# A change to a kernel

A Trainium2 kernel in raw Bass. Each change is traced through the code before it is run; then its result is given, and at the end why.

## The inputs

From the reference program:

~~~python
D_MODEL = 1024
BATCH = 1
SEQ = 1024
DEPTH = 1
DN_HEAD_DIM = 128
DN_WIDTH = D_MODEL // 2
DN_HEADS = DN_WIDTH // DN_HEAD_DIM
SHORT_CONV = 4
GLA_VAL_DIM = 128
GLA_WIDTH = D_MODEL - DN_WIDTH
GLA_HEADS = GLA_WIDTH // GLA_VAL_DIM
GLA_KEY_DIM = GLA_VAL_DIM // 2
GLA_GATE_RANK = 16
GLA_TAU = 16.0
MIX_WIDTH = DN_WIDTH + GLA_WIDTH
IN_SPLITS = (DN_WIDTH, DN_WIDTH, DN_WIDTH, DN_WIDTH, DN_HEADS, DN_HEADS,
             GLA_HEADS * GLA_KEY_DIM, GLA_HEADS * GLA_KEY_DIM, GLA_WIDTH, GLA_WIDTH, GLA_GATE_RANK)
IN_WIDTH = sum(IN_SPLITS)
CHUNK = 64
D_FF = 2816
FFN_CONV = 3
ALPHA = (2.0 * DEPTH) ** 0.25
BETA_INIT = (8.0 * DEPTH) ** -0.25
EPS = 1e-6
_first_inputs = first_inputs
_narrow_inputs = first_inputs
N_ATTN_HEADS = 8
HEAD_DIM = 64
ATTN_WIDTH = N_ATTN_HEADS * HEAD_DIM
N_RG_BLOCKS = 8
RG_WIDTH = 512
RG_BLOCK = RG_WIDTH // N_RG_BLOCKS
MIX_WIDTH_2 = ATTN_WIDTH + RG_WIDTH
IN_COLS = 3 * ATTN_WIDTH + 2 * RG_WIDTH
BAND_BLOCK = 64
CONV_WIDTH = 4
def setup_inputs(seed=0):
    out = dict(first_inputs(seed))
    for name, value in second_inputs(seed + 1).items():
        if name != "x":
            out[name + "_2"] = value
    return out
def setup_inputs(seed=0):
    import zlib
    import numpy as np
    out = dict(_drawn_inputs(seed))
    spreads = {}
    factors = {'norm_mix_g_2': 2.737,
     'conv_b_2': 3.43,
     'rg_a_b_2': 8.0,
     'rg_x_b_2': 8.0,
     'norm_cross_g_2': 8.0,
     'norm_mem_g_2': 8.0,
     'norm_mlp_g_2': 8.0}
    for name, (base, spread) in spreads.items():
        noise = np.random.default_rng([zlib.crc32(name.encode()), seed]).standard_normal(out[name].shape)
        drawn = base * np.exp(spread * noise) if base else spread * noise
        out[name] = __import__('jax').numpy.asarray(drawn.astype(out[name].dtype))
    for name, factor in factors.items():
        out[name] = (out[name] * factor).astype(out[name].dtype)
    return out
~~~

## The kernel

This version passes the check below. Parts that the changes do not touch are left out, as marked.

~~~python
import math
from contextlib import ExitStack
import concourse.bass as bass
from concourse import mybir
F32 = mybir.dt.float32
F32R = mybir.dt.float32r
I32 = mybir.dt.int32
ALU = mybir.AluOpType
ACT = mybir.ActivationFunctionType
AX = mybir.AxisListType.X
P = 128
BANK = 512
D = 1024
KD = D // P
T = 1024
# ... lines 16 to 24 left out
TAU = 16.0
# ... lines 26 to 29 left out
DELTA_LAG = 9
# ... lines 31 to 59 left out
    def new(self, name, *key, step=1):
        sem = self.sem(name)
        self.total[name] += step
        assert (name, *key) not in self.seen, (name, *key)
        self.seen[(name, *key)] = key[0] + 1 if name.startswith("bank") else self.total[name]
        return sem, step
# ... lines 66 to 72 left out
    def wait_ge(self, name, *key):
        sem, value = self.signals.at(name, *key)
        if self.passed.get(name, 0) < value:
            self.passed[name] = value
            self.engine.wait_ge(sem, value)
    def new(self, name, *key, step=1):
        return self.signals.new(name, *key, step=step)
# ... lines 80 to 100 left out
def half(h):
    return slice(h * BANK, (h + 1) * BANK)
# ... lines 103 to 111 left out
def flat_rows(ap):
    while len(ap.shape) > 1:
# ... lines 114 to 116 left out
def projections(k, stage, w, c0, n_cols, split=False, scale=None):
    for c in range(n_cols // P):
        p = k.panel(stage, (c,), rows_of(w, 0, D, c0 + c * P, P), split, scale)
# ... lines 120 to 122 left out
def token_products(k, stage, w, c0, halves, n_k, n_tiles=NT, scale=None, split=False):
    for h in halves:
        for k0 in range(0, n_k, 2):
            rows = None if scale is None else (scale, h)
# ... lines 127 to 157 left out
def in_turn(steps, lag):
    out, at = [], [-lag * n for n in range(len(steps))]
    while any(at[n] < len(s) for n, s in enumerate(steps)):
        for n, s in enumerate(steps):
# ... lines 162 to 165 left out
DELTA_STEPS = (["decay", "rest", "scores", "begin"] + [f"{what}{lv}" for lv in range(1, 7) for what in ("left", "right")] +
# ... lines 167 to 170 left out
GLA_STEPS = ["scores", "values", "prep", "state0", "state1", "norm"]
# ... lines 172 to 178 left out
def spaced(steps):
    out, waiting = [], []
    for delay, step in steps:
# ... lines 182 to 190 left out
def ada_steps(k, part, ring):
    steps = []
    for n in range(2):
        for k2 in range(KD // 2):
# ... lines 195 to 200 left out
            steps.append((0, mult))
# ... lines 202 to 204 left out
        steps.append((1, lambda n=n: k.unit("ada_out", part, n)))
        steps.append((2, turn))
    return steps
def piece_steps(k, stage, w, c0, c, ring, after=(), halves=range(HALVES), split=False):
    steps, panel = [], []
    for h in halves:
        for q in range(4):
            def mult(h=h, q=q):
                if not panel:
                    panel.append(k.panel(stage, (c,), rows_of(w, 0, D, c0 + c * P, P), split))
                if q == 0:
                    k.banks.take((stage, c, h), ring)
                k.unit("piece", stage, c, h, q, panel[0], used=panel[0], last=(stage, c, h))
            steps.append((0, mult))
        steps.append((1, lambda h=h: k.unit("piece_out", stage, c, h)))
        for delay, name in after:
            steps.append((delay, lambda h=h, name=name: k.unit(name, c, h)))
    return steps
def unit_steps(k, c):
    def sums():
# ... lines 225 to 231 stand in the diff
    k.unit("positions")
    k.unit("x_load")
    k.unit("angles")
    for n in range(k.n_vt):
        k.banks.take(("vectors", n))
    k.unit("vectors")
    k.unit("condition")
    for n in range(NT):
        k.unit("moments", 0, n)
    turns = []
    for part in (SH_A, SC_A):
        for delay, step in ada_steps(k, part, tuple(range(8))):
            if delay == 2:
                turns.append(step)
            else:
                step()
        if part == SH_A:
# ... lines 249 to 251 left out
    for step in turns:
# ... lines 253 to 278 left out
            for n in range(4, NT):
                k.unit("ln0_resid", n)
    k.banks.take(("ab",))
    k.unit("decay_gates")
    for h in range(HALVES):
        for c in range(2):
            k.banks.take(("gate2", c, h))
        k.unit("gla_gates", h)
    k.unit("rg_params")
    token_products(k, "gv", w_in, O_GV, (0,), KD, split=True)
    k.unit("gla_start")
    gla_units = [("gla", 0, "prep")] + [("gla", n + (s == "prep"), s) for n in range(NT) for s in GLA_STEPS
                                        if (n, s) != (NT - 1, "prep")]
    dense = []
    for c in range(12):
        after = ((1, "ft_whole"), (4, "conv_silu")) if c == SPLIT_CHUNKS - 1 else ((4, "conv_silu"),)
        dense += piece_steps(k, "qkv", w_in, 0, c, (0, 1, 2, 3), after=after, split=c < SPLIT_CHUNKS)
        if c < 8:
# ... lines 297 to 305 stand in the diff
            k.unit("gla", n, s)
        done = max(done, upto)
    k.unit("delta_start")
    steps = in_turn([[("delta", n, s) for s in DELTA_STEPS] for n in range(NT)], DELTA_LAG)
    k.unit("gate_rows")
    fill = []
    for c, part in enumerate((GT_A, SH_F, SC_F, None)):
        fill += piece_steps(k, "z", w_in, O_Z, c, (6, 7))
        if part is not None:
            fill += ada_steps(k, part, (6, 7))
    for c in range(4):
        fill += piece_steps(k, "gg", w_in, O_GG, c, (6, 7), halves=(0,))
    fill, done = spaced(fill), 0
    for m, (_, n, s) in enumerate(steps):
        for what in delta_banks(s):
            k.banks.take(("delta", n, *what), (5,) if what == ("o",) else (0, 1, 2, 3, 4))
        k.unit("delta", n, s)
        upto = len(fill) * (m + 1) // len(steps)
        for more in fill[done:upto]:
            for step in more:
                step()
        done = upto
        if m == len(steps) // 2:
# ... lines 329 to 352 left out
    late = [step for steps in spaced(ada_steps(k, GT_F, (2, 3))) for step in steps]
# ... lines 354 to 373 left out
    for step in late:
# ... lines 375 to 377 left out
    for step in f3:
        step()
    for step in rows((6, 7)):
# ... lines 381 to 403 left out
        ps = [k.panel("down", (i, h), rows_of(w_down, i * 2 * P, 2 * P, h * BANK, BANK), True, (1, h)) for h in range(2)]
# ... lines 405 to 417 left out
    for step in feats("norm_mem", (0, 1), tuple(range(8))):
# ... lines 419 to 441 left out
    for step in ln_a[:2]:
        step()
    ck(1)
    for step in ln_a[2:]:
# ... lines 446 to 453 left out
    for step in ln_b[:2]:
        step()
    ck(3)
    for step in mix_a:
        step()
    for step in ln_b[2:]:
# ... lines 460 to 464 left out
    for step in mf_a:
# ... lines 466 to 468 left out
    for step in mix_b:
# ... lines 470 to 473 left out
    for step in mf_b:
# ... lines 475 to 504 left out
    k.steps = [(b, 2 * (b // 2) + s // 4, b % 2, s % 4) for b in range(4) for s in range(8)]
# ... lines 506 to 526 left out
    for t in range(len(k.steps)):
        if t + AHEAD < len(k.steps):
            score(t + AHEAD)
        if t + 1 < len(k.steps):
# ... lines 531 to 546 left out
    weigh(len(k.steps) - 1)
# ... lines 548 to 568 left out
    ps = [k.panel("cq", (c,), rows_of(d["w_cq_2"][0], 0, D, c * P, P), True) for c in range(CROSS)]
# ... lines 570 to 629 left out
        ps = first_in if i == 0 else [k.panel("mlp_in", (i, c), rows_of(w_mi, 0, D, (i * 4 + c) * P, P), True)
                                      for c in range(4)]
# ... lines 632 to 689 left out
def memory(k, nc, stack):
    names = {}
    def place(name, shape, dt=F32, at=None):
        nonlocal top
        size = 4
        for n in shape[1:]:
            size *= n
        size = -(-size // 32) * 32
        if at is None:
            at, top = top, top + size
        names[name] = names.get(name, 0) + 1
        unique = name if names[name] == 1 else f"{name}_{names[name]}"
        assert at + size <= limit, (name, at, size)
        return nc.alloc_sbuf_tensor_at(unique, list(shape), dt, offset=at)
    top, limit = 20608, 229344
    k.ident, k.ones, k.upper = (place(n, [P, P]) for n in ("ident", "ones", "upper"))
# ... lines 706 to 721 left out
    first_panel = top
    k.panels = [place(f"panel{n}", [P, D]) for n in range(SLOTS)]
    rows = top
    k.norm_rows = place("norm_rows", [P, 2, D])
    late = top
    k.gate_row = place("gate_row", [P, 2, D])
    k.masks, k.chunk_mask = place("masks", [P, 7, P]), place("chunk_mask", [P, P])
    start = top
    k.ft, k.mixed = place("ft", [P, KD, T]), place("mixed", [P, 8, T])
    after_ft = start + 4 * KD * T
    k.v_feat, k.g_v = place("v_feat", [P, 4, T]), place("g_v", [P, NT, BANK])
    k.xhat0 = place("xhat_ln0", [P, NT, D], at=after_ft)
    k.x_in = place("x_in", [P, NT, D], at=after_ft + 4 * 8 * T)
    second = top
    k.vec_rows = place("vec_rows", [P, k.n_vt, P])
    top = second
    k.norm_rows0 = place("norm_rows0", [P, 2, D], at=start + 4 * D * 34 + 256)
    k.ft_low = place("ft_low", [P, KD, T], F32R, at=start)
    k.ft_high = [place(f"ft_high{n}", [P, m, T], F32R, at=x)
                 for n, (m, x) in enumerate(((4, start + 4 * D * 16), (2, late), (2, rows)))]
    k.high_first = dict(gqk=[place(f"panel_gqk{n}", [P, D], F32R, at=start + 4 * D * (30 + n) + 256) for n in range(3)],
                        gv=[place(f"panel_gv{n}", [P, D], F32R, at=start + 4 * D * (8 + n)) for n in range(3)],
                        qkv=[place(f"panel_qkv{n}", [P, D], F32R, at=start + x) for n, x in
                             enumerate((4 * D * 15, 4 * D * 33 + 256))])
# ... lines 746 to 752 stand in the diff
    k.k_inv, k.kd_tok = place("k_inv", [P, 4, P]), place("kd_tok", [P, 2, P])
    k.at_g, k.sq_g = place("at_g", [P, 4, P]), place("sq_g", [P, 4, P])
    k.kd, k.e_down, k.e_up = (place(n, [P, 2, P]) for n in ("k_dec", "e_down", "e_up"))
    top = second
    k.z = place("z", [P, 4, T])
    k.state = place("state", [P, H4, P], at=rows)
    k.mod_part = place("mod_part", [P, BANK], at=rows + 4 * BANK * 3)
    k.mod_first = [place(f"mod_first{n}", [P, BANK], at=late + 4 * BANK * n) for n in range(4)]
    k.delta = []
    for u in range(2):
        t = Kernel()
        t.g_row = t.ktok = place(f"g_row_ktok{u}", [P, H4, P])
        t.inv_t = place(f"inv_t{u}", [P, H4, P])
        t.decay = t.prod = place(f"decay_prod{u}", [P, H4, P])
        t.q = place(f"qd{u}", [P, H4, P])
        t.rhs, t.lt = place(f"rhs{u}", [P, H4, P]), place(f"lt{u}", [P, H4, P])
        t.ltm = t.vnew = place(f"ltm_vnew{u}", [P, H4, P])
        t.at, t.vtok = place(f"at{u}", [P, H4, P]), place(f"vtok{u}", [P, H4, P], at=rows + 4 * BANK * (1 + u))
# ... lines 771 to 784 left out
    def at(blocks, more=0):
# ... lines 786 to 805 left out
    top = at(24)
    k.u_in = place("u_in", [P, 3 + T])
    top = at(25, 256)
# ... lines 809 to 814 left out
    top = at(24)
# ... lines 816 to 832 left out
    top = at(12)
# ... lines 834 to 843 left out
    k.bank = [stack.enter_context(nc.psum_tensor(f"bank{n}", [P, BANK], F32)) for n in range(8)]
class Shared(Kernel):
    def __init__(self, nc, dram, known, stack):
# ... lines 847 to 860 left out
        for name in VECTORS:
            rows, at, n, done = flat_rows(dram[name]), self.first_col[name], dram[name].size() // P, 0
            while done < n:
# ... lines 864 to 872 left out
    def panel(self, stage, key, src, split, scale=None):
# ... lines 874 to 895 left out
        self.panel_list.append((stage, src, split, scale))
# ... lines 897 to 901 left out
    def unit(self, name, *args, used=None, last=None):
        if used is not None:
            self.release[used] = last
            self.last_use[used] = len(self.order)
        self.order.append((name, args, used))
    def passed(self, p, index, high=False):
        before = self.high_before[p] if high else self.slot_before[p]
# ... lines 909 to 916 left out
        before = (part, 0) if n else {GT_A: None, SH_F: (GT_A, 1), SC_F: (SH_F, 1)}[part]
# ... lines 918 to 936 left out
class Program(Lane):
# ... lines 938 to 940 left out
    def bank(self, *key):
        return self.k.bank[self.k.banks.uses[key][0]]
# ... lines 943 to 984 left out
    def run(self, steps):
        for index, (name, args, used) in enumerate(self.k.order):
            self.before(index, used)
            if name in steps:
                steps[name](*args)
def others(name):
    return [n for n in ("PE", "DVE", "ACT", "POOL", "SP") if n != name]
def tensor_program(k):
    te = k.nc.tensor
    pe = Program(k, te)
# ... lines 995 to 999 left out
    def fill(ins, *key):
        ins.then_inc(*pe.new(*pe.filled(*key)))
    def barrier(n):
        te.drain().then_inc(*pe.new("PE_phase", n))
        for name in others("PE"):
            pe.wait_ge(f"{name}_phase", n)
    def vectors():
        pe.wait_ge("constants", "ident")
        pe.wait_ge("vectors_loaded", len(k.loads) - 1)
        for n in range(k.n_vt):
            ps = free("vectors", n)
            fill(te.transpose(ps[:, 0:P], k.vec_rows[:, n, :], k.ident[:]), "vectors", n)
    def ada(i, n, k2, p):
        pe.wait_ge("condition_silu")
        pe.wait_ge("panel_loaded%d" % k.slot[p], p)
        ps = free("ada", i, n) if k2 == 0 else pe.bank("ada", i, n)
        w = k.view(p)
        for kk in range(2):
            c = 2 * k2 + kk
            rows = slice(c % 4 * 32, c % 4 * 32 + 32)
            m = te.matmul(ps[rows, :], k.cond[:, c:c + 1].broadcast_to([P, 32]), w[:, kk, :], start=(c < 4), stop=(c >= 4))
# ... lines 1021 to 1024 left out
    def ada_turn(i, n):
# ... lines 1026 to 1028 left out
        ps = free("ada_col", i, n)
        if i in (GT_A, GT_F):
            m = te.matmul(ps[:], k.quads[:].broadcast_to([P, P]), src[:], start=True, stop=True)
        else:
            for j in range(4):
                m = te.matmul(ps[:, j:j + 1], src[:, tile(j)], k.quads[:], start=(j == 0), stop=(j == 3))
        fill(m, "ada_col", i, n)
    def norm_features(s, tiles, chunks):
        for j in chunks:
            ps = free("feat", s, tiles[0], j)
            for i, n in enumerate(tiles):
                pe.wait_ge("normed" if s in (0, 1) else "scaled", s, n)
                src = k.xhat0[:, n, :] if s == 0 else k.xhat[k.xhat_use[(s, n)][0]]
                m = te.transpose(ps[:, tile(i)], src[:, tile(j)], k.ident[:])
            fill(m, "feat", s, tiles[0], j)
    def wide(ps, lhs, rhs, start, stop):
        pairs = [(lhs[0], rhs[0])] + ([(lhs[0], rhs[1]), (lhs[1], rhs[0])] if len(lhs) > 1 else [])
        for j, (a, b) in enumerate(pairs):
            m = te.matmul(ps, a, b, start=(start and j == 0), stop=(stop and j == len(pairs) - 1))
# ... lines 1048 to 1059 left out
        ps = free(stage, c, h)
# ... lines 1061 to 1074 left out
        ps = free(stage, c, h) if q == 0 else pe.bank(stage, c, h)
# ... lines 1076 to 1126 left out
    def rab(h):
        pe.wait_ge("rab_loaded", 3)
        ps = free("rab", h)
        for kk in range(KD):
            pe.features_ready(0, 4 * h + 4, (kk,))
            m = te.matmul(ps[0:RANK + 8, :], k.w_rab[:, kk, :], k.ft[:, kk, half(h)], start=(kk == 0), stop=(kk == KD - 1))
        fill(m, "rab", h)
    def decay_gates():
        for h in range(HALVES):
            pe.wait_ge(*pe.evicted("rab", h))
        ps = free("ab")
        for n in range(NT):
            m = te.transpose(ps[:, n * 24:(n + 1) * 24], k.rab[:, tile(n)], k.ident[0:RANK + 8, 0:RANK + 8])
        fill(m, "ab")
    def per_head(key, lhs, rhs_of, width=P):
        ps = free(*key)
        for h in range(H4):
            m = te.matmul(ps[:, tile(h)], lhs(h), rhs_of(h), start=True, stop=True)
        fill(m, *key)
    def turned(key, src):
        ps = free(*key)
        for h in range(H4):
            m = te.transpose(ps[:, tile(h)], src(h), k.ident[:])
        fill(m, *key)
    def delta(n, s):
# ... lines 1152 to 1155 left out
        if s == "decay":
# ... lines 1157 to 1159 left out
            fill(te.matmul(ps[:, 0:H4], k.upper[:], k.log_a[:, n, 0:H4], start=True, stop=True), "delta", n, "g_col")
        elif s == "scores":
            pe.wait_ge("conv_silu", 11, 1)
            pe.wait_ge("unit_length", 7)
# ... lines 1164 to 1170 left out
        elif s.startswith("left"):
# ... lines 1172 to 1178 left out
            for h in range(H4):
                m = te.matmul(ps[:, h * GC:(h + 1) * GC], t.ltm[:, h, :], blocks(t.inv, lv, 0)[:, h], start=True, stop=True)
# ... lines 1181 to 1183 left out
        elif s.startswith("right"):
# ... lines 1185 to 1190 left out
            if lv < 6:
                ps = free("delta", n, s, "x")
                for h in range(H4):
                    m = te.matmul(ps[:, h * GC:(h + 1) * GC], t.inv_t[:, h, :], blocks(t.prod, lv, 0)[:, h], start=True,
                                  stop=True)
                fill(m, "delta", n, s, "x")
            else:
                ps = free("delta", n, s, "xt")
                for h in range(H4):
                    m = te.matmul(ps[0:GC, h * GC:(h + 1) * GC], t.prod[:, h, 0:GC], t.inv_t[:, h, GC:P], start=True,
                                  stop=True)
                fill(m, "delta", n, s, "xt")
        elif s == "carry":
            pe.wait_ge(*(pe.evicted("delta", n - 1, "st") if n else ("delta_dve", "state")))
            per_head(("delta", n, "ks"), keys, lambda h: k.state[:, h, :])
        elif s == "solve":
            pe.wait_ge("delta_dve", n, "rhs")
            pe.wait_ge(*pe.evicted("delta", n, "right6", "xt"))
            per_head(("delta", n, "vn"), lambda h: t.inv_t[:, h, :], lambda h: t.rhs[:, h, :])
        elif s == "out":
            pe.wait_ge(*pe.evicted("delta", n, "vn"))
            pe.wait_ge("delta_dve", n, "qd")
            ps = free("delta", n, "o")
            for h in range(H4):
                te.matmul(ps[:, tile(h)], k.state[:, h, :], t.q[:, h, :], start=True, stop=False)
                m = te.matmul(ps[:, tile(h)], t.vnew[:, h, :], t.at[:, h, :], start=False, stop=True)
            fill(m, "delta", n, "o")
            pe.wait_ge("delta_dve", n, "ktok")
            per_head(("delta", n, "st"), lambda h: t.ktok[:, h, :], lambda h: t.vnew[:, h, :])
        elif s == "norm":
            pe.wait_ge("delta_act", n, "square")
            ps = free("delta", n, "rms")
            fill(te.matmul(ps[:], k.ones[:], words(t.sq), start=True, stop=True), "delta", n, "rms")
    def length(c):
# ... lines 1225 to 1231 stand in the diff
        for c in range(2):
            ps = free("gate2", c, h)
            fill(te.matmul(ps[:], k.w_g2[:, c * P:(c + 1) * P], k.rab[0:RANK, half(h)], start=True, stop=True),
                 "gate2", c, h)
    def gla(n, s):
        if s == "scores":
            pe.wait_ge("gla_pool", n, "k_inv")
            pe.wait_ge("gla_dve", n, "q")
            ps = free("gla", n, "at")
            for h in range(4):
                m = te.matmul(ps[:, tile(h)], k.k_inv[:, h, :], k.g_qk[:, h // 2, tile(n)], start=True, stop=True)
            fill(m, "gla", n, "at")
            pe.wait_ge("gla_dve", n, "k_dec")
            ps = free("gla", n, "kt")
            for pr in range(2):
                m = te.transpose(ps[:, tile(pr)], k.kd[:, pr, :], k.ident[:])
            fill(m, "gla", n, "kt")
        elif s == "values":
# ... lines 1250 to 1252 left out
            for h in range(4):
                m = te.matmul(ps[:, tile(h)], k.g_v[:, n, tile(h)], k.at_g[:, h, :], start=(h == 0), stop=False)
            pe.wait_ge(*pe.evicted("gla", n, "kt"))
            banks = [free("gla", n, f"add{c}") for c in range(2)]
            for pr in range(2):
                for c in range(2):
                    rows, cols = slice(c * GC, (c + 1) * GC), slice(pr * 2 * P, (pr + 1) * 2 * P)
                    m = te.matmul(banks[c][:, cols], k.kd_tok[rows, pr, :], k.g_v[rows, n, cols], start=True, stop=True)
                    if pr:
                        fill(m, "gla", n, f"add{c}")
        elif s.startswith("state"):
# ... lines 1264 to 1269 left out
            for h in range(4):
                m = te.matmul(ps[:, h * P + c * GC:h * P + (c + 1) * GC], k.st_g[:, h, :],
# ... lines 1272 to 1277 left out
        elif s == "norm":
            pe.wait_ge("gla_act", n, "square")
            ps = free("gla", n, "rms")
            fill(te.matmul(ps[:], k.ones[:], words(k.sq_g), start=True, stop=True), "gla", n, "rms")
    def up(c, g, h, p):
        w = panel(p)
        ps = free("up", c, g, h)
# ... lines 1285 to 1307 left out
        ps = free("rg", i, g, h)
# ... lines 1309 to 1312 left out
    def rglru(i):
        pe.wait_ge("gates_loaded", 7)
        pe.wait_ge("rglru_dve", i, "uc")
        for z in range(2):
            for ty in range(2):
                for h in range(HALVES):
                    ps = free("rg_gate", i, z, ty, h)
                    fill(te.matmul(ps[:], k.gates_w[:, i, ty * 2 + z, :], k.uc[:, half(h)], start=True, stop=True),
                         "rg_gate", i, z, ty, h)
    def score(t):
        b, pair, hf, j = k.steps[t]
# ... lines 1324 to 1333 left out
        for k0, c0, count in near:
            for hb, rows in enumerate(heads):
                te.matmul(banks[hb][:, c0:c0 + count], k.mix2[rows, pair, tile(n)],
                          k.k_feat[rows, pair, k0:k0 + count], start=True, stop=True)
        pe.wait_ge("first_by_class" if pair == 0 else "by_class", pair, 1)
        for hb, rows in enumerate(heads):
            fill(te.matmul(banks[hb][:, WINDOW:2 * WINDOW],
                           k.by_class[rows, pair, 0, half(hf)][:, j * P:(j + 1) * P],
                           k.by_class[rows, pair, 1, j * WINDOW:(j + 1) * WINDOW], start=True, stop=True), "score", t, hb)
    def turn(t):
        for hb in range(2):
            pe.wait_ge("weights_done", t, hb)
            ps = free("turn", t, hb)
            for kk in range(4):
                m = te.transpose(ps[:, tile(kk)], k.scores[(2 * t + hb) % len(k.scores)][:, tile(kk)], k.ident[:])
            fill(m, "turn", t, hb)
    def weigh(t):
        b, pair, hf, j = k.steps[t]
# ... lines 1352 to 1355 left out
        ps = free("weigh", t)
        for hb in range(2):
            pe.wait_ge(*pe.evicted("turn", t, hb))
            for side in range(2):
                for c in range(2):
                    v = k.v_class[:, j, c, 2 * pair + hb, :] if side else k.v_near[:, (n + c) % NT, 2 * pair + hb, :]
                    at = (2 * side + hb) * (HD + 1)
                    m = te.matmul(ps[:, at:at + HD + 1], k.p_t[(2 * t + hb) % 4][:, 2 * side + c, :], v,
                                  start=(hb == side == c == 0), stop=(hb == side == c == 1))
        fill(m, "weigh", t)
    def out_turn(b, pair, hf):
        pe.wait_ge("scaled_out", b)
        heads = slice(pair % 2 * 2, pair % 2 * 2 + 2)
        for side in range(2):
            ps = free("out_turn", pair, hf, side)
            for j in range(4):
                m = te.transpose(ps[:, tile(j)], words(k.heads_out[b % 2][:, side, j, heads, :]), k.ident[:])
            fill(m, "out_turn", pair, hf, side)
    def ck(c, p):
        w = panel(p)
        pe.features_ready("norm_mem", 2)
        ps = free("ck", c)
        for kk in range(KD):
            m = te.matmul(ps[:, 0:MEM], w[0][:, kk, :], k.mem_ft[:, kk, :], start=(kk == 0), stop=(kk == KD - 1))
        fill(m, "ck", c)
    def c_score(i, u, head, n):
        pe.wait_ge(*pe.evicted("cq", head, n // 4))
        pe.wait_ge(*pe.evicted("ck", head))
        ps = free("c_score", i, u)
        fill(te.matmul(ps[:, 0:MEM], k.c_q[:, head, tile(n)], k.k_mem[:, head, :], start=True, stop=True),
             "c_score", i, u)
    def c_turn(i, u):
        pe.wait_ge("c_weights_done", i, u)
        ps = free("c_turn", i, u)
        for kk in range(2):
            m = te.transpose(ps[:, tile(kk)], k.c_scores[u % len(k.c_scores)][:, tile(kk)], k.ident[:])
        fill(m, "c_turn", i, u)
    def c_weigh(i, u0, head, hf):
# ... lines 1394 to 1397 left out
        ps = free("c_weigh", i, u0)
        for kk in range(2):
            m = te.matmul(ps[:], k.v_mem[:, kk, tile(head)], k.p_tc[hf][:, kk, :], start=(kk == 0), stop=(kk == 1))
# ... lines 1401 to 1403 left out
        ps = free("mlp_in", i, c, h)
# ... lines 1405 to 1417 left out
    pe.run(dict(down_row=down_row, length=length, barrier=barrier, vectors=vectors, ada=ada, ada_turn=ada_turn, rab=rab, piece=piece,
# ... lines 1419 to 1423 left out
def vector_program(k):
# ... lines 1425 to 1436 left out
    def before(index, used):
        if used is None or used not in lowered:
            return
        while lower_turn[0] < len(lowered) and lower_turn[0] <= lowered.index(used) + (3 if used in outputs else 1) and \
# ... lines 1441 to 1444 left out
    v.before = before
    def evict(ins, *key):
        ins.then_inc(*v.new(*v.evicted(*key)))
# ... lines 1448 to 1466 left out
        ps = v.bank("ada_col", i, n)
# ... lines 1468 to 1476 left out
    def modulation(s):
# ... lines 1478 to 1485 left out
        dve.tensor_tensor(k.in_bias[:, s, :], sc, k.col(b, 0, KD), ALU.mult).then_inc(*v.new("modulation", s, "bias"))
        v.wait_ge("modulation", s, "bias")
# ... lines 1488 to 1513 left out
        x, y, step = k.newton[:, 0, cols], k.rstd[:, cols], k.newton[:, 1, cols]
# ... lines 1515 to 1523 left out
            did(dve.scalar_tensor_tensor(y, step, 1.5, y, ALU.add, ALU.mult), *(("step", n) if n < 3 else (4,)))
# ... lines 1525 to 1527 left out
        x, y, step = k.newton[:, 0, 0:NT], k.rstd[:, 0:NT], k.newton[:, 1, 0:NT]
# ... lines 1529 to 1539 left out
                did(dve.scalar_tensor_tensor(y, step, 1.5, y, ALU.add, ALU.mult), "step", n)
# ... lines 1541 to 1634 left out
        ps = v.bank(stage, c, h)
# ... lines 1636 to 1723 left out
        dve.tensor_tensor(out, out, x, ALU.add).then_inc(*v.new(f"{name}_softplus", *key, "done"))
# ... lines 1725 to 1740 left out
    def delta_start():
        dve.memset(k.state[:], 0.0).then_inc(*v.new("delta_dve", "state"))
    def delta(n, s):
# ... lines 1744 to 1819 left out
                v.wait_ge(*v.filled("delta", n - 2, "vn"))
            v.wait_ge(*v.filled("delta", n, "ks"))
            evict(dve.tensor_tensor(t.rhs[:], heads(("delta", n, "ks")), spread(t.g_col[:, 1, :], 2, P), ALU.mult),
                  "delta", n, "ks")
            v.wait_ge(*v.evicted("delta", n, "vt"))
            v.wait_ge(*v.evicted("delta", n, "ks"))
            did(dve.tensor_tensor(t.rhs[:], t.vtok[:], t.rhs[:], ALU.subtract), "rhs")
        elif s == "out":
            v.wait_ge(*v.filled("delta", n, "o"))
            did(dve.tensor_tensor(k.state[:], k.state[:], spread(t.g_col[:, 3, :], 2, P), ALU.mult), "state")
            v.wait_ge(*v.filled("delta", n, "st"))
            done("state")
            evict(dve.tensor_tensor(words(k.state), words(k.state), v.bank("delta", n, "st")[:], ALU.add),
                  "delta", n, "st")
        elif s == "norm":
            v.wait_ge("delta_act", n, "rms")
            evict(dve.scalar_tensor_tensor(k.mixed[:, 0:4, tok], heads(("delta", n, "o")), k.col("dn_norm_g"), t.sq[:],
                                           ALU.mult, ALU.mult), "delta", n, "o")
# ... lines 1838 to 1844 stand in the diff
            v.wait_ge("gla_keep", "ones")
            dve.memset(k.keep[:].rearrange("p (n t) -> p n t", t=GC)[:, :, 0], 0.0).then_inc(*v.new("gla_keep", "all"))
        for c in range(2):
            v.wait_ge(*v.filled("gate2", c, h))
            if h:
                v.wait_ge("gla_sum", h - 1)
            evict(dve.tensor_scalar(k.cum_tmp[:, c, :], v.bank("gate2", c, h)[:], k.col("gla_b_gate", c), -1.0, ALU.add,
                                    ALU.mult), "gate2", c, h)
        v.wait_ge(*v.evicted("gate2", 0, h))
        cum = k.cum[:, :, half(h)]
        softplus("gla", k.cum_tmp[:], cum, v.evicted("gate2", 1, h), h)
        v.wait_ge("gla_keep", "all")
        v.wait_ge("gla_softplus", h, "done")
        for c in range(2):
            m = dve.tensor_tensor_scan(k.cum_tmp[:, c, :], k.keep[:], cum[:, c, :], 0.0, ALU.mult, ALU.add)
        m.then_inc(*v.new("gla_scan", h))
        v.wait_ge("gla_scan", h)
        dve.tensor_copy(cum, k.cum_tmp[:]).then_inc(*v.new("gla_sum", h))
    def gla(n, s):
# ... lines 1864 to 1880 left out
            evict(dve.tensor_tensor(k.at_g[:], v.bank("gla", n, "at")[:].rearrange("p (h c) -> p h c", h=4),
                                    spread(k.chunk_mask[:], 1, 4), ALU.mult), "gla", n, "at")
        elif s.startswith("state"):
# ... lines 1884 to 2061 left out
    def score(t):
        b, pair, hf, j = k.steps[t]
# ... lines 2064 to 2081 left out
    def weigh(t):
        b, pair, hf, j = k.steps[t]
# ... lines 2084 to 2089 left out
        ps = v.bank("weigh", t)[:, 0:4 * (HD + 1)].rearrange("p (s h d) -> p s h d", s=2, h=2)
# ... lines 2091 to 2162 left out
    v.run(dict(deviations=deviations, rg_edges=rg_edges, gated_split=gated_split, mix_split=mix_split, down_row=down_row, rows_add=rows_add, norm_scale_rows=norm_scale_rows, unit_length=unit_length, barrier=barrier, constants=constants, vectors=vectors, ada_turn=ada_turn, piece_out=piece_out, ln0_norm=ln0_norm,
# ... lines 2164 to 2170 left out
def scalar_program(k):
# ... lines 2172 to 2175 left out
    def halve(p):
# ... lines 2177 to 2201 left out
        elif k.panel_list[p][0] in ("w_out", "cq") and k.high_at[p] not in (4, 5):
            a.wait_ge(*a.filled("weigh", len(k.steps) - 1))
# ... lines 2204 to 2219 left out
    def mix_split(c, h):
        last = len(k.steps) - 1
# ... lines 2222 to 2230 left out
    def before(index, used):
        if used is None or not k.panel_list[used][2]:
            return
        while split_turn[0] < len(splits) and split_turn[0] <= k.split_index[used] + (3 if k.panel_list[used][0] in ("w_out", "cq") else 1 if k.panel_list[used][0] == "w_o" else
# ... lines 2235 to 2239 left out
    a.before = before
    def evict(ins, *key):
        ins.then_inc(*a.new(*a.evicted(*key)))
# ... lines 2243 to 2256 left out
    def norm_features(s, tiles, chunks):
# ... lines 2258 to 2261 left out
        for j in chunks:
# ... lines 2263 to 2271 left out
            if s == 0:
                m = act.activation(k.ft[:, j, cols], ps, ACT.Identity, scale=k.in_scale[:, 0, j:j + 1],
                                   bias=k.in_bias[:, 0, j:j + 1])
            else:
                out = {"norm_mem": k.mem_ft, "norm_mlp": k.ft3[0], "norm_mix": k.ft4[0], "norm_cross": k.ft5[0]}[s]
                m = act.activation(out[:, j, cols], ps, ACT.Copy, scale=k.col(s + "_g_2", j))
# ... lines 2278 to 2290 left out
    def norm_apply(s, n, n0):
# ... lines 2292 to 2296 left out
        act.activation(x[:], src[:, n, :], ACT.Copy, scale=k.rstd[:, c:c + 1]).then_inc(*a.new("scaled", s, n))
# ... lines 2298 to 2302 left out
        ps = a.bank(stage, c, h)
# ... lines 2304 to 2314 left out
        dst, before = k.quadrants(i, n)
# ... lines 2316 to 2338 left out
    def z_gate(c, h):
        a.wait_ge(*a.evicted("z", c, h))
        z = k.z[:, c, half(h)]
        act.activation(z, z, ACT.Silu).then_inc(*a.new("z_silu", c, h))
    def softplus(name, x, *key):
        a.wait_ge(f"{name}_softplus", *key, "minus")
        act.activation(x[:], x[:], ACT.Exp).then_inc(*a.new(f"{name}_exp", *key))
        a.wait_ge(f"{name}_exp", *key)
        act.activation(x[:], x[:], ACT.Ln, bias=k.one[:], scale=1.0).then_inc(*a.new(f"{name}_log", *key))
    def rab(h):
        a.wait_ge(*a.filled("rab", h))
        evict(act.copy(k.rab[:, half(h)], a.bank("rab", h)[0:RANK + 8, :]), "rab", h)
    def decay_gates():
        a.wait_ge("rab_loaded", 3)
        act.activation(k.heads[:, 0, :], k.heads[:, 0, :], ACT.Exp).then_inc(*a.new("decay_rate"))
        softplus("decay", k.ab_tmp)
    def unit_length(c):
# ... lines 2356 to 2366 stand in the diff
            ins.then_inc(*a.new("delta_act", n, *what))
        if s == "decay":
            if n > 1:
                a.wait_ge(*a.filled("delta", n - 2, "st"))
            a.wait_ge(*a.filled("delta", n, "g_row"))
            evict(act.copy(words(t.g_row), a.bank("delta", n, "g_row")[:]), "delta", n, "g_row")
        elif s == "rest":
            a.wait_ge("delta_dve", n, "min")
            did(act.activation(t.decay[:], t.decay[:], ACT.Exp), "decay")
            act.activation(t.g_col[:, 1, :], t.g_col[:, 4, :], ACT.Exp)
            act.activation(t.g_col[:, 2, :], t.g_col[:, 2, :], ACT.Exp)
            did(act.activation(t.g_col[:, 3, :], t.g_row[:, :, P - 1], ACT.Exp), "end")
            a.wait_ge("delta_act", n, "end")
            did(act.activation(t.g_row[:], t.g_row[:], ACT.Exp), "g_row")
        elif s == "scores":
            if n > 1:
                a.wait_ge("delta_dve", n - 2, "rhs")
# ... lines 2384 to 2398 left out
        elif s == "norm":
# ... lines 2400 to 2402 left out
            evict(act.activation(words(t.sq), a.bank("delta", n, "rms")[:], ACT.Ln, bias=k.eps_col[:], scale=1.0 / P),
                  "delta", n, "rms")
            a.wait_ge(*a.evicted("delta", n, "rms"))
            did(act.activation(words(t.sq), words(t.sq), ACT.Exp, scale=-0.5), "rms")
    def gla_gates(h):
        softplus("gla", k.cum_tmp, h)
    def gla(n, s):
        if s == "prep":
# ... lines 2411 to 2417 left out
            act.activation(k.e_down[:], cum, ACT.Exp, scale=-1.0 / TAU)
            act.activation(k.kd[:], k.kd[:], ACT.Exp, scale=1.0 / TAU).then_inc(*a.new("gla_prep", n, "down"))
            act.activation(k.g_last[:, n % 2], cum.rearrange("p c (n t) -> p c n t", t=GC)[:, :, :, GC - 1], ACT.Exp,
                           scale=-1.0 / TAU)
            act.activation(k.e_up[:], cum, ACT.Exp, scale=1.0 / TAU).then_inc(*a.new("gla_prep", n, "up"))
# ... lines 2423 to 2429 left out
        elif s == "norm":
# ... lines 2431 to 2435 left out
            evict(act.activation(words(k.sq_g), a.bank("gla", n, "rms")[:], ACT.Ln, bias=k.eps_col[:], scale=1.0 / P),
                  "gla", n, "rms")
            a.wait_ge(*a.evicted("gla", n, "rms"))
            act.activation(words(k.sq_g), words(k.sq_g), ACT.Exp, scale=-0.5).then_inc(*a.new("gla_act", n, "rms"))
# ... lines 2440 to 2468 left out
    def rglru(i):
# ... lines 2470 to 2475 left out
        for z in range(2):
            for ty, dst in ((0, k.ra[z]), (1, k.ri[z])):
                for h in range(HALVES):
                    a.wait_ge(*a.filled("rg_gate", i, z, ty, h))
                    evict(act.activation(dst[:, half(h)], a.bank("rg_gate", i, z, ty, h)[:], ACT.Sigmoid,
                                         bias=par[:, 5 + ty * 2 + z:6 + ty * 2 + z]), "rg_gate", i, z, ty, h)
        for z in range(2):
            for h in range(HALVES):
                a.wait_ge(*a.evicted("rg_gate", i, z, 0, h))
            act.activation(k.th[z][:], k.ra[z][:], ACT.Tanh, scale=k.npar[:, i, z:z + 1])
            act.activation(k.a_[z][:], k.ra[z][:], ACT.Exp, scale=par[:, 9 + z:10 + z]).then_inc(
# ... lines 2487 to 2501 left out
    def weights(t):
        b, pair, hf, j = k.steps[t]
        own = k.row_stat[b % 2][:, 0, :, 0, :].rearrange("p (s j) h -> p s j h", s=2)
        for hb in range(2):
            s, h = k.scores[(2 * t + hb) % len(k.scores)], pair % 2 * 2 + hb
            a.wait_ge("score_least", t, hb)
            for side in range(2):
                m = act.activation(s[:, side * WINDOW:(side + 1) * WINDOW], s[:, side * WINDOW:(side + 1) * WINDOW],
                                   ACT.Exp, bias=own[:, side, j, h:h + 1], scale=-1.0)
# ... lines 2511 to 2517 left out
    def merge(b):
        a.wait_ge("merge_dve", b, "less")
        act.activation(k.factor[:], k.factor[:], ACT.Exp, scale=-1.0).then_inc(*a.new("merge_factor", b))
# ... lines 2521 to 2532 left out
    def c_score(i, u, head, n):
# ... lines 2534 to 2538 left out
        evict(act.activation(s[:], a.bank("c_score", i, u)[:, 0:MEM], ACT.Exp, bias=st[:, 0:1], scale=-1.0,
                             accum_out=st[:, 2:3]), "c_score", i, u)
    def c_finish(i, u):
        s, st = k.c_scores[u % len(k.c_scores)], k.c_stat[:, u % len(k.c_scores), :]
        a.wait_ge("c_over", i, u)
        act.activation(s[:], s[:], ACT.Copy, scale=st[:, 3:4]).then_inc(*a.new("c_weights_done", i, u))
# ... lines 2545 to 2556 left out
    a.run(dict(to_tokens=to_tokens, ft_high=ft_high, gated_split=gated_split, by_class=by_class, mix_split=mix_split, keep=keep, unit_length=unit_length, barrier=barrier, vectors=vectors, condition=condition, ada_out=ada_out, conv_silu=conv_silu,
# ... lines 2558 to 2569 left out
def gpsimd_program(k):
# ... lines 2571 to 2592 left out
    def before(index, used):
        if used is None or used not in worked:
            return
        while turn[0] < len(worked) and turn[0] <= worked.index(used) + SPLITS - 1 and \
# ... lines 2597 to 2604 left out
    g.before = before
# ... lines 2606 to 2609 left out
    def constants():
        pool.memset(k.ones[:], 1.0).then_inc(*g.new("constants", "ones"))
        g.wait_ge("constants", "ones")
        pool.affine_select(out=k.ident[:], in_=k.ones[:], compare_op=ALU.is_equal, fill=0.0, base=0, pattern=[[-1, P]],
                           channel_multiplier=1).then_inc(*g.new("constants", "ident"))
        pool.affine_select(out=k.upper[:], in_=k.ones[:], compare_op=ALU.is_ge, fill=0.0, base=0, pattern=[[1, P]],
# ... lines 2616 to 2618 left out
        for lv in range(7):
            s = 1 << lv
            view = k.masks[:, lv, :].rearrange("p (n h c) -> p n h c", h=2, c=s)[:, :, 1, :]
            ones_v = k.ones[:].rearrange("p (n h c) -> p n h c", h=2, c=s)[:, :, 1, :]
# ... lines 2623 to 2659 left out
            g.wait_ge("rope_sum", "rk", pair, 1)
            pool.tensor_copy(k.by_class[:, pair, 0, :].rearrange("p (h r x) -> p h r x", h=2, r=CLASSES),
                             k.mix2[:, pair, :].rearrange("p (h x r) -> p h r x", h=2, r=CLASSES))
            pool.tensor_copy(k.by_class[:, pair, 1, :].rearrange("p (r x) -> p r x", r=CLASSES),
                             k.k_feat[:, pair, :].rearrange("p (x r) -> p r x", r=CLASSES)).then_inc(
                                 *g.new("by_class", pair, 1))
    def delta(n, s):
        t = k.delta[n % 2]
        if s.startswith("left"):
            lv = int(s[4:])
            if lv == 1:
                g.wait_ge("delta_dve", n, "inv_t")
                g.wait_ge(*g.filled("delta", n, "lt"))
            else:
                g.wait_ge(*g.filled("delta", n, f"left{lv - 1}"))
            pool.tensor_tensor(t.ltm[:], t.lt[:], spread(k.masks[:, lv, :], 1, H4), ALU.mult).then_inc(
                *g.new("delta_pool", n, "ltm", lv))
# ... lines 2677 to 2688 stand in the diff
        pool.memset(k.k_inv[:], 0.0).then_inc(*g.new("gla_zero"))
        g.wait_ge("gla_zero")
    def gla(n, s):
        if s == "prep":
            for c in (2, 3):
                g.wait_ge(*g.evicted("gqk", c, n // 4))
            g.wait_ge("gla_prep", n, "up")
            if n:
                g.wait_ge(*g.filled("gla", n - 1, "at"))
            for hb in range(2):
                rows = slice(hb * GLA_K, (hb + 1) * GLA_K)
                m = pool.tensor_tensor(k.k_inv[rows].rearrange("p (a b) t -> p a b t", b=2)[:, :, hb, :],
                                       k.g_qk[rows, 2:4, tile(n)], k.e_up[rows], ALU.mult)
            m.then_inc(*g.new("gla_pool", n, "k_inv"))
            g.wait_ge("gla_pool", n, "k_inv")
    def up(c, g_, h, p):
        if g_ == 0:
# ... lines 2706 to 2743 left out
def sync_program(k):
# ... lines 2745 to 2754 left out
    def before(index, used):
        if used is None:
            return
        while turn[0] < len(k.panel_list) and turn[0] <= used + SLOTS - 1 and k.passed(turn[0], index):
            load(turn[0])
            turn[0] += 1
    sp.before = before
# ... lines 2762 to 2937 left out
~~~

## The check

Each version is built for the chip and then run in the instruction-level simulator with its race detector on. The run must end, and the outputs must be finite and agree with the reference within bounds. A version can fail by a data race, a semaphore race, a deadlock, NaN or inf, wrong values, a read of memory that it has not written, or a refusal by the build. The simulator fills memory that was never written with NaN and refuses most reads of bytes that still belong to an earlier tile.

## Change 1, to the kernel above

~~~diff
--- before.py
+++ after.py
@@ -225,7 +225,7 @@
         for h in range(HALVES):
             k.banks.take(("length", c, h), (0, 1, 2, 3))
         k.unit("length", c)
-    return [(6, sums), (8, lambda: k.unit("unit_length", c))]
+    return [(8, sums), (10, lambda: k.unit("unit_length", c))]
 def schedule(k):
     d = k.dram
     k.unit("constants")
@@ -297,9 +297,13 @@
             dense += unit_steps(k, c)
     dense, done = spaced(dense), 0
     for m, steps in enumerate(dense):
-        for step in steps:
+        upto = len(gla_units) * (m + 1) // (len(dense) - 4)
+        steps[0]()
+        while done < min(upto, len(gla_units)) and gla_units[done][2].startswith("state"):
+            k.unit("gla", *gla_units[done][1:])
+            done += 1
+        for step in steps[1:]:
             step()
-        upto = len(gla_units) * (m + 1) // (len(dense) - 4)
         for _, n, s in gla_units[done:upto]:
             for what in GLA_BANKS.get(s, ()):
                 k.banks.take(("gla", n, what), (4,) if what == "o" else (5, 6, 7))
@@ -746,7 +750,7 @@
     k.pre = [place(f"conv_in{n}", [P, 3 + T]) for n in range(2)]
     top = second + 8 * D + 256
     k.g_qk, k.cum = place("g_qk", [P, 4, T]), place("cum", [P, 2, T])
-    k.length = place("length", [P, T], at=top)
+    k.length = [place("length", [P, T], at=top), place("length_odd", [P, T], at=start + 4 * D * 36 + 256)]
     k.cum_tmp = place("cum_tmp", [P, 2, BANK])
     k.rab, k.keep, k.w_g2 = place("rab", [RANK + 8, T]), place("keep", [P, BANK]), place("w_g2", [RANK, 2 * P])
     k.st_g = place("st_g", [P, H4, P])
@@ -1225,7 +1229,7 @@
         for h in range(HALVES):
             pe.wait_ge("length_squares", c, h)
             ps = free("length", c, h)
-            fill(te.matmul(ps[:], k.ones[:], k.length[:, half(h)], start=True, stop=True), "length", c, h)
+            fill(te.matmul(ps[:], k.ones[:], k.length[c % 2][:, half(h)], start=True, stop=True), "length", c, h)
     def gla_gates(h):
         pe.wait_ge("gate2_loaded")
         pe.wait_ge(*pe.evicted("rab", h))
@@ -1838,7 +1842,7 @@
     def unit_length(c):
         v.wait_ge("length_root", c)
         x = k.mixed[:, c, :]
-        dve.tensor_tensor(x, x, k.length[:], ALU.mult).then_inc(*v.new("unit_length", c))
+        dve.tensor_tensor(x, x, k.length[c % 2][:], ALU.mult).then_inc(*v.new("unit_length", c))
     def gla_gates(h):
         if h == 0:
             dve.memset(k.keep[:], 1.0).then_inc(*v.new("gla_keep", "ones"))
@@ -2356,11 +2360,11 @@
         bias, scale = (k.eps_q, float(P)) if c < 4 else (k.eps_col, 1.0)
         for h in range(HALVES):
             a.wait_ge(*a.filled("length", c, h))
-            evict(act.activation(k.length[:, half(h)], a.bank("length", c, h)[:], ACT.Ln, bias=bias[:], scale=scale),
+            evict(act.activation(k.length[c % 2][:, half(h)], a.bank("length", c, h)[:], ACT.Ln, bias=bias[:], scale=scale),
                   "length", c, h)
         a.wait_ge(*a.evicted("length", c, 0))
         a.wait_ge(*a.evicted("length", c, 1))
-        act.activation(k.length[:], k.length[:], ACT.Exp, scale=-0.5).then_inc(*a.new("length_root", c))
+        act.activation(k.length[c % 2][:], k.length[c % 2][:], ACT.Exp, scale=-0.5).then_inc(*a.new("length_root", c))
     def delta(n, s):
         t = k.delta[n % 2]
         def did(ins, *what):
@@ -2677,12 +2681,12 @@
     def conv_silu(c, h):
         if c > 7:
             return
-        if c:
-            g.wait_ge("unit_length", c - 1)
+        if c > 1:
+            g.wait_ge("unit_length", c - 2)
         g.wait_ge("gla_sum", 1)
         g.wait_ge("conv_silu", c, h)
         x = k.mixed[:, c, half(h)]
-        pool.tensor_tensor(k.length[:, half(h)], x, x, ALU.mult).then_inc(*g.new("length_squares", c, h))
+        pool.tensor_tensor(k.length[c % 2][:, half(h)], x, x, ALU.mult).then_inc(*g.new("length_squares", c, h))
         g.wait_ge("length_squares", c, h)
     def gla_start():
         pool.memset(k.st_g[:], 0.0)
~~~

### Trace

1. The diff, in its order.
- `unit_steps`: delays of `sums` and `unit_length` go from 6 and 8 to 8 and 10.
- Dense loop: `steps[0]()` runs first, then pending gla "state" units are emitted, then `steps[1:]`. The bank takes for the remaining units are unchanged.
- `memory`: `k.length` becomes a list. The even buffer stays at `top`; `length_odd`, 4096 bytes per partition, sits at `start + 4 * D * 36 + 256`.
- PE `length`, DVE `unit_length`, ACT `unit_length` (Ln and Exp) and Pool `conv_silu` index `k.length[c % 2]`.
- Pool `conv_silu`: the wait on `unit_length` c-1 becomes c-2, from c = 2 on.

2. Delays. For chunk c, `conv_silu` has delay 4 after a half's last multiply and `sums` now has delay 8. Could PE reach `length(c)` before the squares exist? PE runs `pe.wait_ge("length_squares", c, h)` for both halves, so data order does not depend on the delay. ACT waits on `filled("length", c, h)` and DVE on `length_root` c. The delay hunk alone is harmless.

3. Dense loop. Does pulling "state" units forward skip a bank take? The new inner loop calls no `k.banks.take`, whereas the old one took every entry of `GLA_BANKS.get(s, ())`. The table lies in omitted lines, and so do the lines that choose `ps` for "state". The visible bank keys are at and kt in "scores", add0 and add1 in "values", and rms in "norm". PE "values" starts the at_g products and "state" adds to the same column layout, consistent with an "o" bank taken earlier. Nothing printed shows a missing take. The counter is sound: `done` advances only to `upto`, and `done = max(done, upto)` keeps it there. Whether `spaced` can give an empty list for `steps[0]()` is in omitted lines.

4. Reuse of the two buffers in themselves. Pool at c = 2 overwrites `length[0]` after `unit_length` 0. That DVE multiply follows `length_root` 0, which follows both Ln evictions, which follow both PE fills. All readers of chunk 0 are therefore finished. Chunk 3 against chunk 1 has the same chain. At c = 1 there is no previous length user in the odd buffer, so dropping that wait is right only if every other tile's use of those bytes is ordered against the squares.

5. Who owns the bytes of `length_odd`? One block is 4 * D = 4096 bytes, counted from `start`.
- `ft` [P, 8, 1024]: blocks 0 to 8. `mixed`: 8 to 16. `v_feat`: 16 to 20. `g_v` [P, 8, 512]: 20 to 24. So `second` is block 24.
- `top = second + 8 * D + 256`: block 26 + 256 bytes. The two `conv_in` buffers need 2 * 4128 = 8256 bytes, which fit the 8448.
- `g_qk` 16384 bytes: 26 to 30. `cum` 8192: 30 to 32. `length` has `at=top`, block 32, and does not advance `top`. `cum_tmp` 4096: 32 to 33. `rab` 4096: 33 to 34.
- `keep` 2048, `w_g2` 1024, `st_g` 2048, `k_inv` 2048, `kd_tok` 1024: 8192 together, 34 to 36.
- `at_g` 2048: 36 to 36.5. `sq_g` 2048: 36.5 to 37. `kd`, `e_down`, `e_up` follow to 37.75.
All from block 26 carry the +256. `length_odd` at block 36 + 256 therefore covers exactly `at_g` (first half) and `sq_g` (second half).

6. Constants in that sum. NT, H4 and RANK are in omitted lines, so they need support. The `ab` transpose uses `n * 24` with RANK + 8 rows, giving RANK = 16. A [P, H4, P] tile is written through `words` against a 512-column bank, giving H4 = 4. NT = T / P = 8. The other placements agree: `norm_rows0` at 34 + 256 ends at 36 + 256. The early `gqk` panels cover 30 to 33.

7. Are `at_g` and `sq_g` live at the same time as odd chunks? `gla_units` holds 6 * 8 = 48 units, spread over the whole `dense` list by `upto = len(gla_units) * (m + 1) // (len(dense) - 4)`. The 12 chunks give 96 multiply steps, hence about one gla unit per two steps. Chunk 1's multiplies are positions 8 to 15, if `spaced` advances on each multiply, and its second-half `conv_silu` comes some four or five later, when about 8 to 10 gla units are out, so tile n = 1 is in progress. Chunks 3, 5 and 7 overlap later tiles in the same manner. Every tile uses both buffers: DVE writes `k.at_g[:]` from the "at" bank, PE "values" reads `k.at_g[:, h, :]`, ACT writes `words(k.sq_g)`, PE "norm" reads it.

8. Does any wait order the Pool write against them? For c = 1, Pool waits only on `gla_sum` 1 and `conv_silu` 1, h, besides its own queue's earlier waits. `gla_sum` 1 comes from the gates, before all gla tiles. `conv_silu` 1, h is ACT's conv result, whose inputs stem from an earlier piece. Pool's gla work waits on `filled("gla", n - 1, "at")`, which precedes the DVE write of `at_g`. It does not cover that write or PE's "values" read. The DVE mask multiply into `at_g` depends on the PE fill of "at"; that PE "scores" needs `k_inv`, not `length_squares` of the chunk. Engines have separate instruction streams and are ordered only by semaphores, as the Trainium skill's architecture page says, so the two writes can meet. Some transitive orders may exist through ACT or PE, but they cannot cover all pairs.

9. Suppose a schedule does order them. The squares of an odd chunk must survive from `conv_silu` (delay 4) to PE `length` (8), and the logs and their exponentials within `unit_length` (10). With one gla unit each two positions, `at_g` or `sq_g` writes fall inside some of those windows. On a chip the result would then be corrupted norms or gla scores. Conversely, the squares overwrite masked scores before PE reads them.

10. Other checks. The new operand is an F32 SBUF tile with 128 partitions and 512 or 1024 columns, legal for Pool, PE, ACT and DVE. `place` checks only `limit`, and deliberate overlaps are normal there, so the builder has no printed reason to refuse. No new wait closes a cycle: c-2 is weaker than c-1.

11. Forecast. The double-buffering logic is sound, but the odd buffer lies byte for byte on the live `at_g` and `sq_g`. Pool's squares against DVE's `at_g` write or PE's read have no ordering wait. The race detector should report this first.

Verdict before the run: it fails with a data race (chance of passing: 4 in 100).

### Result

The version failed with a data race.

~~~text
RaceCondition: Single-core race (core 0)
WRITE(at_g_122) without proper synchronization with prior op WRITE(length_odd_114) which is Pool instruction #54, but this WRITE is only synchronized with Pool instructions through #53.
Prior Instruction I-23373 :  PL TensorTensor wait:S[conv_silu]>=3 out=[dt.float32@length_odd_114_set:[[1024, 128], [1, 512]]] in=[dt.float32@mixed_90_set+1024:[[8192, 128], [1, 512]], dt.float32@mixed_90_set+1024:[[8192, 128], [1, 512]]] op=AluOpType.mult  update:S[length_squares]++1
Current Instruction I-15297 : DVE TensorTensor wait:S[bank7_filled]>=8 out=[dt.float32@at_g_122_set:[[512, 128], [1, 512]]] in=[dt.float32@bank7_set:[[512, 128], [1, 512]], dt.float32@chunk_mask_88_set:[[128, 128], [0, 4], [1, 128]]] op=AluOpType.mult  update:S[bank7_evicted]++1
~~~

## Trying a fix

Steps 5, 7 and 8 found it: Pool instruction #54, waiting `conv_silu` >= 3 (chunk 1, half 0), writes `length_odd` over `at_g`, which the DVE mask multiply writes. The repair needs 4096 bytes dead once `gla_sum` 1 arrives: `keep`, `w_g2` and 1024 added bytes.

~~~diff
--- before.py
+++ after.py
@@ -751,7 +751,8 @@
     top = second + 8 * D + 256
     k.g_qk, k.cum = place("g_qk", [P, 4, T]), place("cum", [P, 2, T])
-    k.length = [place("length", [P, T], at=top), place("length_odd", [P, T], at=start + 4 * D * 36 + 256)]
+    k.length = [place("length", [P, T], at=top), place("length_odd", [P, T], at=start + 4 * D * 34 + 256)]
     k.cum_tmp = place("cum_tmp", [P, 2, BANK])
     k.rab, k.keep, k.w_g2 = place("rab", [RANK + 8, T]), place("keep", [P, BANK]), place("w_g2", [RANK, 2 * P])
+    top = start + 4 * D * 35 + 256
     k.st_g = place("st_g", [P, H4, P])
     k.k_inv, k.kd_tok = place("k_inv", [P, 4, P]), place("kd_tok", [P, 2, P])
~~~

Block 34 + 256 then holds only `keep` and `w_g2`. The last scan and both `gate2` evictions precede `gla_sum` 1, for which Pool waits before its first square. `st_g` and its followers move up 1024 bytes, ending at block 38 + 256. The main risk is `limit`, since `start` rests on left-out lines. The shift also changes which delta tiles lie over the gla tiles, and a race in the reordered state units may have been hidden. Chance of passing: 72 in 100.

The patched version passed the check.

The run confirms that the moved odd buffer, the 1024 added bytes and the shifted tiles fit under `limit` and race nowhere in the simulator; the patched version was not run on a chip. It cures the fault: both buffers, the c-2 wait and the early "state" units stay, and no wait is added. It gives up 1024 bytes per partition. The forecast's risks over `start` and the delta tiles rested on left-out lines. Its sentence that block 34 + 256 holds only `keep` and `w_g2` is too strong: `norm_rows0`, placed at `start + 4 * D * 34 + 256`, covers the same bytes, and its users are in left-out lines. That `keep` and `w_g2` have no later user also rests partly on left-out lines; the run found no race on any of these tiles.

## Why change 1 failed

The check's rule decides the case: two writes to one place by different engines need a semaphore path between them. The Trainium skill's overview says the same of the chip, where engines run independently and unsynced concurrent access is a hazard.

Before the change the only length buffer lay over `cum_tmp`. `g.wait_ge("gla_sum", 1)` protected those bytes, and the wait on `unit_length` c-1 protected the buffer's own reuse. On a chip the squares or masked scores could be overwritten (not run).

The trace in hindsight. The forecast was right, and by the true cause. Step 5 decided it: the recount gives 8192 bytes from `keep` to `kd_tok`, so `at_g` starts at block 36 + 256. Step 8 named the order that is missing. Its "they cannot cover all pairs" was a guess, which the message bears out for one pair. Step 3 left open whether `spaced` yields an empty list. The failing version reached the simulator, so `steps[0]()` raised nothing there. The patched version keeps the early "state" units and passes, so that move is no fault. Steps 3 and 7 rested on left-out lines of `GLA_BANKS` and `spaced`. Step 9's corrupted values were not seen in a run.

To carry over. When a second buffer is added at a hand-computed address, add up the placements to see which tiles already hold those bytes. Then look for a semaphore path between the new writer and every user of those tiles, because `place` checks only the limit.
